# A change to a kernel

A Trainium2 kernel in raw Bass. Each change is traced through the code before it is run; then its result is given, and at the end why.

## The inputs

From the reference program:

~~~python
D_MODEL = 1024
BATCH = 1
SEQ = 256
DEPTH = 2
N_A_LAYERS = DEPTH // 2
N_B_LAYERS = DEPTH - N_A_LAYERS
EPS = 1e-6
N_ADA = 6
MLSTM_HEADS = 4
MLSTM_QK_DIM = D_MODEL // (2 * MLSTM_HEADS)
MLSTM_V_DIM = D_MODEL // MLSTM_HEADS
MLSTM_CHUNK = 64
GATE_SOFTCAP = 15.0
MLSTM_QK_W = MLSTM_HEADS * MLSTM_QK_DIM
MLSTM_V_W = MLSTM_HEADS * MLSTM_V_DIM
MLSTM_PROJ = 2 * MLSTM_QK_W + MLSTM_V_W + D_MODEL + 2 * MLSTM_HEADS
FOX_HEADS = 8
FOX_HEAD_DIM = D_MODEL // FOX_HEADS
Q_BLOCK = 128
PEER_HEADS = 8
PEER_KEYS = 128
PEER_EXPERTS = PEER_KEYS * PEER_KEYS
PEER_QUERY_DIM = 256
PEER_HALF = PEER_QUERY_DIM // 2
PEER_TOPK = 16
PEER_TOKEN_CHUNK = 128
kernel_name = "yoco_mlstm_fox_peer_adaln"
F32 = jnp.float32
_drawn_inputs = setup_inputs
def setup_inputs(seed: int = 0) -> dict:
    key = jax.random.key(seed)
    ks = jax.random.split(key, 26)
    D = D_MODEL
    s = D ** -0.5
    def nrm(k, shape, scale):
        return jax.random.normal(k, shape, F32) * scale
    def gain(k, shape):
        return 1.0 + 0.02 * jax.random.normal(k, shape, F32)
    return {
        "x": nrm(ks[0], (BATCH, SEQ, D), 1.0),
        "c": nrm(ks[1], (BATCH, D), 1.0),
        "ada_w": nrm(ks[2], (DEPTH, D, N_ADA * D), s),
        "ada_b": nrm(ks[3], (DEPTH, N_ADA * D), 0.02),
        "mix_norm": gain(ks[4], (DEPTH, D)),
        "ffn_norm": gain(ks[5], (DEPTH, D)),
        "a_w_in": nrm(ks[6], (N_A_LAYERS, D, MLSTM_PROJ), s),
        "a_b_i": nrm(ks[7], (N_A_LAYERS, MLSTM_HEADS), 0.1),
        "a_b_f": 3.0 + 3.0 * jax.random.uniform(ks[8], (N_A_LAYERS, MLSTM_HEADS), F32),
        "a_h_norm": gain(ks[9], (N_A_LAYERS, D)),
        "a_w_out": nrm(ks[10], (N_A_LAYERS, D, D), s),
        "kv_ada_w": nrm(ks[11], (D, 2 * D), s),
        "kv_ada_b": nrm(ks[12], (2 * D,), 0.02),
        "kv_norm": gain(ks[13], (D,)),
        "kv_w": nrm(ks[14], (D, 2 * D + FOX_HEADS), s),
        "kv_b_f": 2.0 + 0.5 * jax.random.normal(ks[15], (FOX_HEADS,), F32),
        "kv_k_norm": gain(ks[16], (FOX_HEAD_DIM,)),
        "b_w_qo": nrm(ks[17], (N_B_LAYERS, D, 2 * D), s),
        "b_q_norm": gain(ks[18], (N_B_LAYERS, FOX_HEAD_DIM)),
        "b_w_out": nrm(ks[19], (N_B_LAYERS, D, D), s),
        "peer_wq": nrm(ks[20], (DEPTH, D, PEER_HEADS * PEER_QUERY_DIM), s),
        "peer_subkeys": nrm(ks[21], (DEPTH, 2, PEER_KEYS, PEER_HALF), PEER_HALF ** -0.5),
        "peer_u": nrm(ks[22], (DEPTH, PEER_EXPERTS, D), s),
        "peer_v": nrm(ks[23], (DEPTH, PEER_EXPERTS, D), PEER_HEADS ** -0.5),
    }
def setup_inputs(seed=0):
    import zlib
    import numpy as np
    out = dict(_drawn_inputs(seed))
    spreads = {}
    factors = {'a_b_i': 8.0,
     'a_h_norm': 3.208,
     'kv_ada_b': 4.393,
     'kv_norm': 6.573,
     'kv_k_norm': 7.718,
     'b_q_norm': 8.0}
    for name, (base, spread) in spreads.items():
        noise = np.random.default_rng([zlib.crc32(name.encode()), seed]).standard_normal(out[name].shape)
        drawn = base * np.exp(spread * noise) if base else spread * noise
        out[name] = __import__('jax').numpy.asarray(drawn.astype(out[name].dtype))
    for name, factor in factors.items():
        out[name] = (out[name] * factor).astype(out[name].dtype)
    return out
~~~

## The kernel

This version passes the check below. Parts that the changes do not touch are left out, as marked.

~~~python
from contextlib import ExitStack
import concourse.bass as bass
from concourse import mybir
F32 = mybir.dt.float32
F32R = mybir.dt.float32r
U32 = mybir.dt.uint32
ALU = mybir.AluOpType
ACT = mybir.ActivationFunctionType
AX = mybir.AxisListType
P = 128
D = 1024
DC = D // P
T = 256
G = T // P
# ... lines 15 to 17 left out
N_ADA = 6
ML_H = 4
# ... lines 20 to 22 left out
FX_H = 8
# ... lines 24 to 27 left out
PR_K = 16
PR_ROWS = 2 * PR_H
SEL = PR_H * PR_K
WCOLS = 512
MODS = 2 * N_ADA * DC + 2 * DC
def mod_col(layer, what):
    return (layer * N_ADA + what) * DC
SH1, SC1, G1, SH2, SC2, G2 = range(N_ADA)
KV_SH = 2 * N_ADA * DC
KV_SC = KV_SH + DC
MIX_NORM, FFN_NORM, KV_NORM, H_NORM, K_NORM, Q_NORM = 0, 2 * DC, 4 * DC, 5 * DC, 6 * DC, 6 * DC + 1
GAINS = 6 * DC + 2
class Count:
    def __init__(self):
        self.n = 0
    def up(self):
        self.n += 1
        return self.n
class Chip:
    def __init__(self, nc, ctx):
# ... lines 48 to 50 left out
        self.mod = sb("mod", [P, MODS])
# ... lines 52 to 54 left out
        self.cs = sb("silu_c", [P, DC])
# ... lines 56 to 60 left out
        self.bank = [ctx.enter_context(nc.psum_tensor(f"bank{k}", [P, 512], F32)) for k in range(8)]
# ... lines 62 to 72 left out
    def sem(self, name):
        self.sems.append(self.nc.alloc_semaphore(f"{self.tag}_{name}"))
        return self.sems[-1]
class AdaSum:
    WIDE = 2 * D
    def __init__(self, ph, chip, mats, slots=3):
        self.chip, self.mats, self.n_slots = chip, mats, slots
# ... lines 80 to 86 stand in the diff
            self.pieces += [(m, k, col, width) for k in range(DC) for col in range(0, cols, width)]
            self.last.append(len(self.pieces))
    def load(self, eng, first_piece=0, pieces=None):
        for n in range(first_piece, len(self.pieces))[:pieces]:
            m, k, col, width = self.pieces[n]
            if n >= self.n_slots:
                eng.wait_ge(self.added, n - self.n_slots + 1)
            w, first = self.mats[m][0:2]
# ... lines 95 to 101 stand in the diff
            factor = self.chip.cs[:, k:k + 1]
            eng.wait_ge(self.loaded[n % self.n_slots], 16 * (n // self.n_slots + 1))
            if k == 0:
                eng.tensor_scalar(dst, src, factor, None, ALU.mult).then_inc(self.added, 1)
            else:
                eng.wait_ge(self.added, n - self.mats[m][2] // width + 1)
                eng.scalar_tensor_tensor(out=dst, in0=src, scalar=factor, in1=dst, op0=ALU.mult, op1=ALU.add
                                         ).then_inc(self.added, 1)
    def pe(self, eng, ps):
        at = 0
        for m, (_, _, cols, _) in enumerate(self.mats):
            eng.wait_ge(self.added, self.last[m])
            for j in range(cols // P):
                mm = eng.matmul(ps[:, at:at + 1], self.acc[m][:, j * P:(j + 1) * P], self.chip.ones[:, 0:1],
# ... lines 116 to 122 stand in the diff
            n = cols // P
            eng.tensor_tensor(self.chip.mod[:, col:col + n], self.chip.mod[:, col:col + n], ps[:, at:at + n],
                              ALU.add).then_inc(done, 1)
            at += n
def adaln_vectors(nc, chip, a):
    with ExitStack() as ctx:
        ph = Phase(nc, ctx, "ada")
        ada = AdaSum(ph, chip, [(a["ada_w"][0], 0, 2 * D, mod_col(0, SH1))])
        cs = chip.cs
# ... lines 132 to 136 left out
        vec_ps, mod_done, gains_done, pool_step = (
            ph.sem(n) for n in ("vec_ps", "mod_done", "gains_done", "pool_step"))
        mps, bps, gps = chip.bank[0], chip.bank[1], chip.bank[2]
        block = ctx.enter_context(nc.Block())
        @block.sync
        def _(eng):
            eng.dma_start(cs[:, :], a["c"].rearrange("o (p k) -> (o p) k", k=DC)).then_inc(c_in, 16)
            ada.load(eng)
            eng.wait_ge(x_in, 16 * G)
        @block.scalar
        def _(eng):
# ... lines 148 to 155 left out
            for dst, src, at, n in rows:
                eng.dma_start(dst[at:at + n, :], src).then_inc(rows_in, 16)
# ... lines 158 to 160 left out
            eng.activation(sig[:, :], cs[:, :], ACT.Sigmoid).then_inc(sig_done, 1)
            eng.wait_ge(const_done, 4)
            eng.activation(chip.minus_ident_r[:, :], chip.ident[:, :], ACT.Copy, scale=-1.0)
            eng.activation(chip.iota_r[:, :], chip.iota[0:1, :], ACT.Copy)
            eng.activation(chip.ones_r[:, :], chip.ones[0:1, :], ACT.Copy)
            eng.wait_ge(vec_ps, 2)
            eng.activation(chip.gains[:, :], gps[:, 0:GAINS], ACT.Copy).then_inc(gains_done, 1)
# ... lines 168 to 176 left out
            eng.iota(chip.iota[:, :], [[1, P]], base=0, channel_multiplier=0,
                     allow_small_or_imprecise_dtypes=True).then_inc(const_done, 1)
        @block.vector
        def _(eng):
# ... lines 181 to 191 stand in the diff
            eng.wait_ge(const_done, 4)
            eng.wait_ge(rows_in, 16 * 8)
            eng.transpose(bps[:, 0:MODS], vb[:, :], chip.ident[0:MODS, 0:MODS]).then_inc(vec_ps, 1)
            eng.transpose(gps[:, 0:GAINS], vg[:, :], chip.ident[0:GAINS, 0:GAINS]).then_inc(vec_ps, 1)
            ada.pe(eng, mps)
class Norm:
    def __init__(self, ph, chip, shift, scale, gain, tag="", xhl=None, like=None):
        self.chip, self.shift, self.scale, self.gain, self.like = chip, shift, scale, gain, like
        self.xs = like.xs if like else ph.sb(f"xs{tag}", [P, G, D])
# ... lines 201 to 206 left out
        self.squared, self.scaled, self.turned, self.done = (
            ph.sem(f"norm_{n}{tag}") for n in ("squared", "scaled", "turned", "done"))
# ... lines 209 to 213 left out
    def act_hi(self, eng):
        split_hi(eng, self.xnT, self.xhl, self.done, self.hi)
    def dve_lo(self, eng):
        split_lo(eng, self.xnT, self.xhl, self.hi, self.lo)
    def dve(self, eng):
        n = Count()
        chip = self.chip
        eng.scalar_tensor_tensor(out=self.coef[:, :], in0=chip.mod[:, self.scale:self.scale + DC], scalar=1.0,
                                 in1=chip.gains[:, self.gain:self.gain + DC], op0=ALU.add, op1=ALU.mult
                                 ).then_inc(self.step, 1)
        eng.wait_ge(self.step, n.up())
        if not self.like:
            eng.wait_ge(self.squared, G)
            eng.tensor_scalar(self.ss[:, :], self.ss[:, :], 1.0 / D, EPS, ALU.mult, ALU.add).then_inc(self.mean, 1)
            eng.wait_ge(self.root, 1)
            for g in range(G):
                eng.tensor_scalar(self.xs[:, g, :], chip.x[:, g, :], self.ss[:, g:g + 1], None,
                                  ALU.mult).then_inc(self.scaled, 1)
        for c in range(DC):
            eng.wait_ge(self.turned, c // 2 + 1)
            at = (c % 2) * T
            eng.tensor_scalar(self.xnT[:, c, :], chip.bank[c // 2][:, at:at + T], self.coef[:, c:c + 1],
                              chip.mod[:, self.shift + c:self.shift + c + 1], ALU.mult, ALU.add
                              ).then_inc(self.done, 1)
# ... lines 238 to 240 left out
    def pe(self, eng):
        if not self.like:
            eng.wait_ge(self.scaled, G)
        turn_to_features(eng, self.chip, self.xs, self.turned)
def split_hi(eng, src, parts, ready, hi_done):
    for half in range(2):
        c = slice(half * DC // 2, (half + 1) * DC // 2)
        eng.wait_ge(ready, (half + 1) * DC // 2)
        eng.activation(parts[:, c, 0, :], src[:, c, :], ACT.Copy).then_inc(hi_done, 1)
def split_lo(eng, src, parts, hi_done, lo_done):
    for half in range(2):
        c = slice(half * DC // 2, (half + 1) * DC // 2)
        eng.wait_ge(hi_done, half + 1)
        eng.tensor_tensor(parts[:, c, 1, :], src[:, c, :], parts[:, c, 0, :].bitcast(F32), ALU.subtract
# ... lines 255 to 257 left out
def turn_to_features(eng, chip, src, turned):
    for c in range(DC):
        for g in range(G):
            at = (c % 2) * T + g * P
            mm = eng.transpose(chip.bank[c // 2][:, at:at + P], src[:, g, c * P:(c + 1) * P], chip.ident[:, :])
        if c % 2:
            mm.then_inc(turned, 1)
VECTOR = "vector"
class Project:
    SLOTS = 3
    def __init__(self, ph, blocks, tag="", slots=None):
        self.blocks = blocks
        self.slots = slots or [ph.sb(f"wst{tag}{k}", [P, DC, WCOLS]) for k in range(self.SLOTS)]
        self.loaded = [ph.sem(f"w_loaded{tag}{k}") for k in range(self.SLOTS)]
        self.done = ph.sem(f"projected{tag}")
        self.units, self.last = [], []
# ... lines 274 to 281 stand in the diff
            eng.dma_start(self.slots[b % self.SLOTS][:, :, 0:width],
                          w.rearrange(rows, p=P)[:, :, col:col + width]
                          ).then_inc(self.loaded[b % self.SLOTS], 16)
    def unit(self, eng, u, out, xT):
        b, n = self.units[u]
        _, _, width, fm = self.blocks[b]
        w = self.slots[b % self.SLOTS]
        eng.wait_ge(self.loaded[b % self.SLOTS], 16 * (b // self.SLOTS + 1))
        if fm == VECTOR:
            for c in range(DC):
                mm = eng.matmul(out[0:1, 0:width], xT[:, c:c + 1], w[:, c, 0:width],
                                start=(c == 0), stop=(c == DC - 1))
        elif fm:
# ... lines 295 to 299 left out
        else:
            for c in range(DC):
                mm = eng.matmul(out[:, 0:width], xT[:, c, n * P:(n + 1) * P], w[:, c, 0:width],
                                start=(c == 0), stop=(c == DC - 1))
        mm.then_inc(self.done, 1)
class SplitProject:
    def __init__(self, ph, blocks, slots=3):
        self.blocks, self.n_slots = blocks, slots
        self.slots = [ph.sb(f"wst{k}", [P, DC, WCOLS]) for k in range(slots)]
        self.wh = [ph.sb(f"w_hi{k}", [P, DC, T], F32R) for k in range(2)]
        self.wl = [ph.sb(f"w_lo{k}", [P, DC, T], F32R) for k in range(2)]
        self.loaded = [ph.sem(f"w_loaded{k}") for k in range(slots)]
        self.hi, self.lo, self.done = ph.sem("w_hi_done"), ph.sem("w_lo_done"), ph.sem("projected")
        self.units = 2 * len(blocks)
    def load(self, eng, first_block=0, blocks=None):
        for b in range(first_block, len(self.blocks))[:blocks]:
            w, col, _ = self.blocks[b]
            if b >= self.n_slots:
                eng.wait_ge(self.lo, 2 * (b - self.n_slots + 1))
            eng.dma_start(self.slots[b % self.n_slots][:, :, :],
                          w.rearrange("(c p) n -> p c n", p=P)[:, :, col:col + WCOLS]
                          ).then_inc(self.loaded[b % self.n_slots], 16)
    def source(self, u):
        return self.slots[u // 2 % self.n_slots][:, :, u % 2 * T:(u % 2 + 1) * T]
    def act(self, eng, u):
# ... lines 325 to 327 left out
        eng.wait_ge(self.loaded[b % self.n_slots], 16 * (b // self.n_slots + 1))
        if u >= 2:
            eng.wait_ge(self.done, u - 1)
        eng.activation(self.wh[u % 2][:, :, :], self.source(u), ACT.Copy).then_inc(self.hi, 1)
    def dve(self, eng, u):
        if u >= self.units:
            return
        eng.wait_ge(self.hi, u + 1)
        eng.tensor_tensor(self.wl[u % 2][:, :, :], self.source(u), self.wh[u % 2][:, :, :].bitcast(F32),
                          ALU.subtract).then_inc(self.lo, 1)
    def pe(self, eng, u, out, xhl):
        wh, wl = self.wh[u % 2], self.wl[u % 2]
        eng.wait_ge(self.lo, u + 1)
        for n in range(2):
            at = slice(n * P, (n + 1) * P)
            dst = out[:, n * T:(n + 1) * T]
            for c in range(DC):
                if self.blocks[u // 2][2]:
                    terms = ((wh[:, c, at], xhl[:, c, 0, :]), (wh[:, c, at], xhl[:, c, 1, :]),
                             (wl[:, c, at], xhl[:, c, 0, :]))
                else:
                    terms = ((xhl[:, c, 0, at], wh[:, c, :]), (xhl[:, c, 0, at], wl[:, c, :]),
                             (xhl[:, c, 1, at], wh[:, c, :]))
                for i, (lhsT, rhs) in enumerate(terms):
                    mm = eng.matmul(dst, lhsT, rhs, start=(c == 0 and i == 0), stop=(c == DC - 1 and i == 2))
        mm.then_inc(self.done, 1)
class Residual:
    def __init__(self, ph, chip, gate, banks, diag=None, row=None):
        self.chip, self.gate, self.banks = chip, gate, banks
# ... lines 357 to 365 left out
    def pe(self, eng):
        eng.wait_ge(self.diag_done, DC)
        for half in range(2):
            eng.matmul(self.banks[half][:, :], self.chip.ones[:, :], self.diag[:, half * 512:(half + 1) * 512],
                       start=True, stop=True).then_inc(self.spread, 1)
# ... lines 371 to 375 left out
    def dve_add(self, eng, pieces):
        n = Count()
        eng.wait_ge(self.row_done, 2)
        for wait, y, g, groups, col, width in pieces:
# ... lines 380 to 384 left out
            eng.wait_ge(self.step, n.up())
            x = self.chip.x[:, g:g + groups, col:col + width]
            eng.tensor_tensor(x, x, tmp, ALU.add).then_inc(self.step, 1)
            eng.wait_ge(self.step, n.up())
def mlstm(nc, chip, a):
    with ExitStack() as ctx:
        ph = Phase(nc, ctx, "ml")
        bank = chip.bank
# ... lines 393 to 395 left out
        GATES = 2 * qk + vw + D
        blocks = [(w, GATES, 2 * ML_H, None), (w, 0, WCOLS, True), (w, qk, WCOLS, True)]
        blocks += [(w, 2 * qk + n * WCOLS, WCOLS, False) for n in range(4)]
        blocks += [(a["a_w_out"][0], n * WCOLS, WCOLS, False) for n in range(2)]
        pj = Project(ph, blocks)
        pj.units = [(b, n) for b, n in pj.units if not (b == 0 and n == 1)]
        pj.last = [n - 1 for n in pj.last]
        U_Q, U_K, U_V, U_O, U_OUT = 1, 3, 5, 9, 13
# ... lines 404 to 422 left out
        res = Residual(ph, chip, mod_col(0, G1), [bank[2], bank[3]])
        ada = AdaSum(ph, chip, [(a["ada_w"][0], 2 * D, 4 * D, mod_col(0, G1))])
        mod_done = ph.sem("mod_done")
        b_in, bias_ready, const_done = ph.sem("b_in"), ph.sem("bias_ready"), ph.sem("const_done")
        pool_step, dve_step, act_step = ph.sem("pool_step"), ph.sem("dve_step"), ph.sem("act_step")
# ... lines 428 to 433 left out
        num_ps, num_done, y_done, turned, yT_done = (
            ph.sem(n) for n in ("num_ps", "num_done", "y_done", "turned", "yT_done"))
# ... lines 436 to 458 left out
        def _(eng):
            norm.pe(eng)
            eng.wait_ge(norm.done, DC)
            eng.wait_ge(pj.loaded[0], 16)
# ... lines 463 to 467 left out
            mm.then_inc(pj.done, 1)
# ... lines 469 to 474 left out
            for n, src in enumerate((ai, em)):
                for g in range(G):
                    at = (n * G + g) * ML_H
# ... lines 478 to 509 left out
            eng.wait_ge(y_done, G * ML_H)
# ... lines 511 to 516 left out
        def _(eng):
            norm.act(eng)
            eng.wait_ge(bias_ready, 2)
            eng.wait_ge(pj.done, 1)
# ... lines 521 to 525 left out
            eng.activation(soft[:, :], tf[:, :], ACT.Exp, scale=-CAP).then_inc(act_step, 1)
            eng.wait_ge(act_step, 1)
            eng.activation(soft[:, :], soft[:, :], ACT.Ln, bias=1.0).then_inc(logf_done, 1)
            for u in range(U_Q, U_OUT):
                eng.wait_ge(pj.done, u + 1)
                ps = unit_bank(u)
                if u < U_K:
                    i = 2 * (u - U_Q)
                    eng.activation(qT[:, i:i + 2, :], ps[:, :], ACT.Copy).then_inc(evac, 1)
                elif u < U_V:
                    i = 2 * (u - U_K)
                    eng.activation(kT[:, i:i + 2, :], ps[:, :], ACT.Copy).then_inc(evac, 1)
                elif u < U_O:
                    b, g = divmod(u - U_V, G)
                    eng.activation(vx[:, g, 2 * b:2 * b + 2, 0:ML_DV],
                                   ps[:, :].rearrange("p (h d) -> p h d", h=2), ACT.Copy).then_inc(evac, 1)
                else:
                    b, g = divmod(u - U_O, G)
                    eng.activation(so[:, g, b * WCOLS:(b + 1) * WCOLS], ps[:, :], ACT.Sigmoid).then_inc(evac, 1)
            eng.wait_ge(em_arg, 1)
            eng.activation(em[:, :], em[:, :], ACT.Exp, scale=-1.0).then_inc(em_done, 1)
            eng.wait_ge(cols_done, 2)
            def weights(h):
# ... lines 549 to 553 left out
                eng.activation(pw[k][:, 1, :], bank[(h % 2) * 4][:, P:T], ACT.Exp, bias=acol[:, 0, h:h + 1],
                               scale=-1.0)
                eng.activation(pw[k][:, 2, :], arg[k][:, 1, :], ACT.Exp, bias=acol[:, 1, h:h + 1]
                               ).then_inc(pw_done, 1)
            def take(h):
                for g in range(G):
                    ps = bank[(h % 2) * 4 + 2 + g]
# ... lines 561 to 564 left out
                    eng.activation(num[:, g, h, :], ps[:, 0:ML_DV + 1], ACT.Copy).then_inc(num_done, 1)
# ... lines 566 to 570 left out
            for c in range(DC):
                eng.wait_ge(turned, c // 2 + 1)
                at = (c % 2) * T
                eng.activation(yT[:, c, :], bank[c // 2][:, at:at + T], ACT.Copy,
                               scale=chip.gains[:, H_NORM + c:H_NORM + c + 1]).then_inc(yT_done, 1)
            res.act(eng)
        @block.vector
        def _(eng):
# ... lines 579 to 586 left out
            eng.wait_ge(dve_step, n.up())
            eng.wait_ge(tanh_done, 1)
            eng.scalar_tensor_tensor(out=ai[:, :], in0=ti[:, :], scalar=CAP, in1=B[:, :], op0=ALU.mult,
                                     op1=ALU.subtract).then_inc(dve_step, 1)
            eng.wait_ge(dve_step, n.up())
            eng.tensor_tensor_scan(M[:, :], chip_ones(chip, ML_H), ai[:, :], 0.0, ALU.mult, ALU.max
# ... lines 593 to 599 stand in the diff
            def args(h):
                k = h % 2
                if h >= 2:
                    eng.wait_ge(pw_done, h - 1)
# ... lines 604 to 614 left out
                                         scalar=ML_DK ** -0.5, in1=pw[k][:, :, :], op0=ALU.mult, op1=ALU.mult
                                         ).then_inc(sd_done, 1)
            for h in range(ML_H + 1):
                if h < ML_H:
# ... lines 619 to 625 stand in the diff
            d = num[:, :, :, ML_DV:ML_DV + 1].rearrange("p g h o -> p g (h o)")
            eng.scalar_tensor_tensor(out=den[:, :, :], in0=d, scalar=-1.0, in1=d, op0=ALU.mult,
                                     op1=ALU.max).then_inc(dve_step, 1)
            eng.wait_ge(dve_step, n.up())
            eng.tensor_tensor(den[:, :, :], den[:, :, :], ecol[:, :, :], ALU.max).then_inc(dve_step, 1)
            eng.wait_ge(dve_step, n.up())
            eng.reciprocal(den[:, :, :], den[:, :, :]).then_inc(dve_step, 1)
            eng.wait_ge(dve_step, n.up())
            eng.tensor_tensor(rr[:, :, :], ssq[:, :, :], den[:, :, :], ALU.mult).then_inc(dve_step, 1)
            eng.wait_ge(dve_step, n.up())
            eng.tensor_tensor(rr[:, :, :], rr[:, :, :], den[:, :, :], ALU.mult).then_inc(dve_step, 1)
            eng.wait_ge(dve_step, n.up())
            eng.tensor_scalar(rr[:, :, :], rr[:, :, :], 1.0 / ML_DV, EPS, ALU.mult, ALU.add).then_inc(mean_done, 1)
            eng.wait_ge(root_done, 1)
            eng.tensor_tensor(rr[:, :, :], rr[:, :, :], den[:, :, :], ALU.mult).then_inc(dve_step, 1)
            eng.wait_ge(dve_step, n.up())
            for g in range(G):
                for h in range(ML_H):
                    cols = slice(h * ML_DV, (h + 1) * ML_DV)
                    eng.scalar_tensor_tensor(out=y[:, g, cols], in0=num[:, g, h, 0:ML_DV], scalar=rr[:, g, h:h + 1],
                                             in1=so[:, g, cols], op0=ALU.mult, op1=ALU.mult).then_inc(y_done, 1)
            res.dve_add(eng, [(lambda n=n: eng.wait_ge(pj.done, U_OUT + n + 1), bank[4 + n][:, :], n % G, 1,
                               n // G * WCOLS, WCOLS) for n in range(2 * G)])
def chip_ones(chip, rows):
    return chip.ones[0:rows, 0:1].to_broadcast([rows, T])
def fox(nc, chip, a):
    with ExitStack() as ctx:
        ph = Phase(nc, ctx, "fx")
        bank = chip.bank
        xhl = ph.sb("xhl", [P, DC, 2, T], F32R)
        norm_kv = Norm(ph, chip, KV_SH, KV_SC, KV_NORM, "kv", xhl=xhl)
        norm_q = Norm(ph, chip, mod_col(1, SH1), mod_col(1, SC1), MIX_NORM + DC, "q", xhl=xhl, like=norm_kv)
        wk, wq = a["kv_w"], a["b_w_qo"][0]
        wf = ph.sb("wf", [P, DC, FX_H])
        blocks = [(wk, 0, True), (wk, WCOLS, True), (wk, D, False), (wk, D + WCOLS, False),
                  (wq, 0, True), (wq, WCOLS, True), (wq, D, False), (wq, D + WCOLS, False),
# ... lines 662 to 668 stand in the diff
        so = ph.sb("so", [P, G, D])
        y = norm_kv.xs
        yT = norm_kv.xnT
        bf = ph.sb("bf", [FX_H, 1])
        az, lf, mn = (ph.sb(n, [FX_H, T]) for n in ("az", "lf", "mn"))
        F3 = ph.sb("F3", [FX_H, 3, P])
        F = ph.sb("F", [FX_H, T])
        Fcol = ph.sb("Fcol", [P, G, FX_H])
        sel = ph.sb("sel", [FX_H, FX_H, P])
# ... lines 678 to 686 left out
        nmax = ph.sb("nmax", [P, FX_H, G])
        rsum = ph.sb("rsum", [P, FX_H, G])
        res = Residual(ph, chip, mod_col(1, G1), [bank[2], bank[3]], diag=so[:, 0, :], row=so[:, 1, :])
        f_ps, mod_done = ph.sem("f_ps"), ph.sem("mod_done")
        yT_hi, yT_lo = ph.sem("yT_hi"), ph.sem("yT_lo")
        b_in, const_done, pool_step, dve_step, act_step = (
            ph.sem(n) for n in ("b_in", "const_done", "pool_step", "dve_step", "act_step"))
# ... lines 694 to 699 left out
        row_ps, bias_done, score_ps, lg_done, max_done, pr_done, pT_ps, pT_done, att_ps, y_done = (
            ph.sem(n) for n in ("row_ps", "bias_done", "score_ps", "lg_done", "max_done", "pr_done",
                                "pT_ps", "pT_done", "att_ps", "y_done"))
        turned, yT_done = ph.sem("turned"), ph.sem("yT_done")
        block = ctx.enter_context(nc.Block())
        head_units = list(range(U_K, U_V)) + list(range(U_Q, U_O))
        plain_units = list(range(U_V, U_Q)) + list(range(U_O, U_OUT))
# ... lines 707 to 722 left out
        def _(eng):
            pj.load(eng, 0, 1)
            eng.dma_start(bf[:, :], a["kv_b_f"].rearrange("(h o) -> h o", o=1)).then_inc(b_in, 16)
# ... lines 726 to 734 stand in the diff
            eng.memset(mask[:, :, :], 0.0).then_inc(pool_step, 1)
            eng.wait_ge(pool_step, 2)
            eng.affine_select(out=sel[:, :, :], in_=sel[:, :, :], compare_op=ALU.not_equal, fill=1.0, base=0,
                              pattern=[[-1, FX_H], [0, P]], channel_multiplier=1).then_inc(const_done, 1)
# ... lines 739 to 748 left out
        def _(eng):
            norm_kv.pe(eng)
            eng.wait_ge(norm_kv.done, DC)
            eng.wait_ge(b_in, 32)
            for c in range(DC):
                mm = eng.matmul(bank[0][0:FX_H, 0:T], wf[:, c, :], norm_kv.xnT[:, c, :],
# ... lines 755 to 781 left out
            eng.wait_ge(evac, U_Q - U_V)
# ... lines 783 to 815 left out
            def attend(h):
# ... lines 817 to 819 left out
                if h >= 2:
                    eng.wait_ge(y_done, G * (h - 1))
# ... lines 822 to 826 left out
            for h in range(FX_H + 2):
                if h < FX_H:
                    scores(h)
                if 1 <= h <= FX_H:
                    turn(h - 1)
# ... lines 832 to 843 stand in the diff
            pj.act(eng, 0)
            pj.act(eng, 1)
            norm_kv.act_hi(eng)
            eng.wait_ge(f_ps, 1)
            eng.wait_ge(b_in, 32)
            eng.activation(az[:, :], bank[0][0:FX_H, 0:T], ACT.Abs, bias=bf[:, 0:1]).then_inc(act_step, 1)
            eng.wait_ge(act_step, 1)
            eng.activation(az[:, :], az[:, :], ACT.Exp, scale=-1.0).then_inc(act_step, 1)
            eng.wait_ge(act_step, 2)
            eng.activation(az[:, :], az[:, :], ACT.Ln, bias=1.0).then_inc(logf_done, 1)
            for u in range(U_K, U_OUT):
                if u == U_Q:
                    norm_q.act_hi(eng)
                pj.act(eng, u + 2)
                eng.wait_ge(pj.done, u + 1)
                ps = unit_bank(u)
                if u in head_units:
# ... lines 861 to 863 left out
                    eng.activation(sq[i % 2][:, :, :], ps[:, :], ACT.Square).then_inc(sq_done, 1)
                elif u < U_Q:
                    cols = slice((u - U_V) * T, (u - U_V + 1) * T)
                    eng.activation(v[:, :, cols], ps[:, :].rearrange("p (g d) -> p g d", g=G), ACT.Copy
# ... lines 868 to 872 left out
                if u - 2 in head_units:
# ... lines 874 to 877 left out
                    eng.activation(rb[i % 2][:, :], bank[7][:, :], ACT.Copy).then_inc(rb_done, 1)
# ... lines 879 to 887 left out
            def take(h):
# ... lines 889 to 892 left out
                eng.activation(pT[k][:, :], bank[k * 4 + 2][:, 0:3 * P], ACT.Copy).then_inc(pT_done, 1)
# ... lines 894 to 898 left out
            for c in range(DC):
                eng.wait_ge(turned, c // 2 + 1)
                at = (c % 2) * T
                eng.activation(yT[:, c, :], bank[c // 2][:, at:at + T], ACT.Copy).then_inc(yT_done, 1)
# ... lines 903 to 907 left out
        def _(eng):
# ... lines 909 to 919 left out
            eng.wait_ge(dve_step, n.up())
            eng.tensor_tensor_scan(F[:, :], chip_ones(chip, FX_H), lf[:, :], 0.0, ALU.mult, ALU.add
                                   ).then_inc(dve_step, 1)
            eng.wait_ge(dve_step, n.up())
            eng.tensor_copy(F3[:, 0, :], F[:, 0:P])
            eng.tensor_copy(F3[:, 1:3, :], F[:, :].rearrange("h (g t) -> h g t", g=G)).then_inc(F_done, 1)
            def rms_diag(i):
                k = i % 2
                eng.wait_ge(ss_ps, i + 1)
                eng.tensor_scalar(rcol[k][:, :], bank[3][:, 0:4], 1.0 / FX_D, EPS, ALU.mult, ALU.add
# ... lines 930 to 936 left out
            def normalise(i):
                u = head_units[i]
                gain, dst, at = (K_NORM, kT, 2 * (u - U_K)) if u < U_V else (Q_NORM, qT, 2 * (u - U_Q))
                eng.wait_ge(rb_done, i + 1)
                eng.scalar_tensor_tensor(out=dst[:, at:at + 2, :],
# ... lines 942 to 945 left out
            for u in range(U_K, U_OUT):
                if u == U_Q:
                    norm_q.dve(eng)
                    norm_q.dve_lo(eng)
                pj.dve(eng, u + 2)
                if u - 1 in head_units:
# ... lines 952 to 958 stand in the diff
            def logits(h):
                k = h % 2
                ps, sc = bank[k * 4], bank[k * 4 + 1]
                eng.wait_ge(row_ps, h + 1)
                eng.scalar_tensor_tensor(out=bias[k][:, 0, :], in0=ps[:, 0:P], scalar=Fcol[:, 0, h:h + 1],
                                         in1=mask[:, 0, :], op0=ALU.subtract, op1=ALU.add).then_inc(bias_done, 1)
                eng.scalar_tensor_tensor(out=bias[k][:, 1:3, :], in0=ps[:, P:3 * P].rearrange("p (a s) -> p a s", a=2),
                                         scalar=Fcol[:, 1, h:h + 1], in1=mask[:, 1:3, :],
                                         op0=ALU.subtract, op1=ALU.add).then_inc(bias_done, 1)
# ... lines 968 to 978 left out
            def gate(h):
# ... lines 980 to 983 left out
                eng.wait_ge(dve_step, n.up())
                for g in range(G):
                    eng.scalar_tensor_tensor(out=y[:, g, cols], in0=bank[k * 4 + 3][:, g * FX_D:(g + 1) * FX_D],
                                             scalar=rsum[:, h, g:g + 1], in1=so[:, g, cols],
                                             op0=ALU.mult, op1=ALU.mult).then_inc(y_done, 1)
            for h in range(FX_H + 2):
                if h < FX_H:
# ... lines 991 to 1004 stand in the diff
        self.i = ph.sb("i", [P, G, SEL], F32R)
        self.jT = ph.sb("jT", [SEL, T])
        self.gT = ph.sb("gT", [SEL, T])
def peer_route(nc, chip, a, layer, st):
    with ExitStack() as ctx:
        ph = Phase(nc, ctx, f"rt{layer}")
        bank = chip.bank
        norm = Norm(ph, chip, mod_col(layer, SH2), mod_col(layer, SC2), FFN_NORM + layer * DC)
# ... lines 1013 to 1020 stand in the diff
        skT = ph.sb("skT", [P, 2, PR_KEYS])
        qT = [ph.sb(f"qT{k}", [P, 2, T]) for k in range(3)]
        sc = ph.sb("sc", [P, G, PR_ROWS, PR_KEYS])
# ... lines 1024 to 1036 left out
        row = ph.sb("row", [1, vectors * WCOLS]) if vectors else None
        row_done, vec_ps = ph.sem("row_done"), ph.sem("vec_ps")
        sk_in, sk_ps, sk_done = ph.sem("sk_in"), ph.sem("sk_ps"), ph.sem("sk_done")
        hi_done, lo_done, dve_step = ph.sem("hi_done"), ph.sem("lo_done"), ph.sem("dve_step")
        eq_done, key_done = ph.sem("eq_done"), ph.sem("key_done")
        q_done, sc_ps, sc_done = ph.sem("q_done"), ph.sem("sc_ps"), ph.sem("sc_done")
        diff_done, exp_done, sel_done, turned, taken = (
            ph.sem(n) for n in ("diff_done", "exp_done", "sel_done", "turned", "taken"))
        block = ctx.enter_context(nc.Block())
# ... lines 1046 to 1052 stand in the diff
            eng.wait_ge(hi_done, 1)
# ... lines 1054 to 1059 stand in the diff
                        cell = eq[:, g, half, :, :, :]
                        keys = topf[:, g, 4 * b:4 * b + 4, :].rearrange("p (h two) k -> p h two k", two=2)[:, :, half, :]
                        eng.tensor_tensor(cell, cell, keys.unsqueeze(2).to_broadcast([P, 2, PR_K, PR_K]), ALU.mult
                                          ).then_inc(key_done, 1)
            eng.wait_ge(lo_done, 1)
        @block.tensor
        def _(eng):
# ... lines 1067 to 1071 left out
            eng.wait_ge(norm.done, DC)
            eng.wait_ge(sk_done, 1)
            def queries(u):
                if u >= 4:
                    eng.wait_ge(q_done, u - 3)
                pj.unit(eng, u, bank[4 + u % 4], norm.xnT)
            def scores(u):
# ... lines 1079 to 1081 left out
                for g in range(G):
                    for half in range(2):
                        at = (2 * g + half) * P
                        mm = eng.matmul(bank[u % 4][:, at:at + P], qT[u % 3][:, half, g * P:(g + 1) * P],
# ... lines 1086 to 1093 left out
            if vectors:
                for u in range(vectors):
                    if u >= 2:
                        eng.wait_ge(row_done, u - 1)
                    pj.unit(eng, VEC + u, bank[4 + u % 2], chip.cs)
                eng.wait_ge(row_done, vectors)
                for j in range(4 * vectors):
# ... lines 1101 to 1106 stand in the diff
                    mm = eng.transpose(bank[g][:, n * P:(n + 1) * P], src, chip.ident[:, :])
                mm.then_inc(turned, 1)
        @block.scalar
        def _(eng):
            norm.act(eng)
            eng.wait_ge(sk_ps, 1)
            eng.activation(skT[:, :, :], bank[4][:, 0:2 * P], ACT.Copy).then_inc(sk_done, 1)
            eng.wait_ge(norm.done, DC)
            eng.activation(st.xhl[:, :, 0, :], norm.xnT[:, :, :], ACT.Copy).then_inc(hi_done, 1)
            def take_q(u):
                eng.wait_ge(pj.done, u + 1)
                if u >= 3:
                    eng.wait_ge(sc_ps, u - 2)
                eng.activation(qT[u % 3][:, :, :], bank[4 + u % 4][:, :], ACT.Copy).then_inc(q_done, 1)
            def take_s(u):
                eng.wait_ge(sc_ps, u + 1)
                eng.activation(sc[:, :, 2 * u:2 * u + 2, :], bank[u % 4][:, :].rearrange("p (g r k) -> p g r k", g=G, r=2),
                               ACT.Copy).then_inc(sc_done, 1)
            for u in range(PR_H + 1):
                if u < PR_H:
# ... lines 1127 to 1132 stand in the diff
                               ).then_inc(row_done, 1)
            for b in range(4):
                eng.wait_ge(diff_done, b + 1)
                cell = gate[:, :, 2 * b * PR_K:2 * (b + 1) * PR_K]
                eng.activation(cell, cell, ACT.Exp).then_inc(exp_done, 1)
            for g in range(G):
                eng.wait_ge(turned, g + 1)
                for n, dst in enumerate((st.jT, st.gT)):
                    eng.activation(dst[:, g * P:(g + 1) * P], bank[g][:, n * P:(n + 1) * P], ACT.Copy
                                   ).then_inc(taken, 1)
                eng.activation(st.i[:, g, :], key[:, g, 0, :], ACT.Copy).then_inc(taken, 1)
            eng.wait_ge(taken, 3 * G)
        @block.vector
        def _(eng):
            n = Count()
            norm.dve(eng)
            def top16(rows):
                for values, out, _, _ in rows:
                    eng.max(out[..., 0:8], values).then_inc(dve_step, 1)
                    n.up()
                first = n.n - len(rows)
                for k, (values, out, index, spare) in enumerate(rows):
                    eng.wait_ge(dve_step, first + k + 1)
# ... lines 1156 to 1158 left out
                for k, (_, out, _, spare) in enumerate(rows):
                    eng.wait_ge(dve_step, first + len(rows) + k + 1)
                    eng.max(out[..., 8:16], spare).then_inc(dve_step, 1)
                    n.up()
                for k, (_, out, index, spare) in enumerate(rows):
                    eng.wait_ge(dve_step, first + 2 * len(rows) + k + 1)
# ... lines 1165 to 1175 left out
            def best_pairs(b):
# ... lines 1177 to 1197 left out
                eng.wait_ge(dve_step, n.up())
# ... lines 1199 to 1208 left out
            def take_keys(b):
                for g in range(G):
                    for half in range(2):
                        eng.wait_ge(key_done, 4 * b + 2 * g + half + 1)
                        eng.tensor_reduce(key[:, g, half, 2 * b * PR_K:2 * (b + 1) * PR_K].rearrange("p (h k) -> p h k", h=2),
                                          eq[:, g, half, :, :, :], AX.X, ALU.add).then_inc(dve_step, 1)
                        n.up()
# ... lines 1216 to 1224 left out
            eng.tensor_reduce(gs, gv, AX.X, ALU.add).then_inc(dve_step, 1)
            eng.wait_ge(dve_step, n.up())
            eng.reciprocal(gs, gs).then_inc(dve_step, 1)
            eng.wait_ge(dve_step, n.up())
            eng.tensor_tensor(gv, gv, gs.unsqueeze(2).to_broadcast([P, G * PR_H, PR_K]), ALU.mult
                              ).then_inc(dve_step, 1)
            n.up()
            take_keys(3)
            eng.wait_ge(dve_step, n.n)
# ... lines 1234 to 1244 stand in the diff
    TOK = 4
    HOT = 4
    with ExitStack() as ctx:
        ph = Phase(nc, ctx, f"ex{layer}")
        bank = chip.bank
        act = ph.sb("act", [P, TILES, T])
        stream = [ph.sb(f"stream{k}", [P, D]) for k in range(SLOTS)]
        hi = [ph.sb(f"hi{k}", [P, D], F32R) for k in range(2)]
        lo = [ph.sb(f"lo{k}", [P, D], F32R) for k in range(2)]
# ... lines 1254 to 1257 left out
        res = Residual(ph, chip, mod_col(layer, G2), [bank[4], bank[5]], diag=stream[0], row=stream[1])
        loaded = [ph.sem(f"loaded{k}") for k in range(SLOTS)]
# ... lines 1260 to 1270 left out
        def tiles(eng, body, ahead=None, skip=0):
            if ahead:
                ahead(0, 0)
            first = skip
# ... lines 1275 to 1290 left out
        def _(eng):
            def load_u(t, k):
                eng.wait_ge(slot_free, t + 1)
                eng.dma_start(stream[k][:, :], a["peer_u"][layer][bass.ds(t * P, P), :]).then_inc(loaded[k], 16)
            def load_v(t, k):
                eng.wait_ge(slot_free, t + (TILES + 1))
                eng.dma_start(stream[k][:, :], a["peer_v"][layer][bass.ds(t * P, P), :]).then_inc(loaded[k], 16)
# ... lines 1298 to 1300 left out
        def _(eng):
            eng.sem_inc(slot_free, SLOTS)
            def turn(t, k):
                p = k % 2
                eng.wait_ge(loaded[k], (t - k) * (16 // SLOTS) + 16)
                for half in range(2):
                    eng.wait_ge(half_free, t * 2 + (half + 1))
                    for c in range(4):
                        col = half * 512 + c * P
# ... lines 1310 to 1312 left out
            def dots(t, k):
# ... lines 1314 to 1317 left out
                for c in range(DC):
                    col = slice(c * P, (c + 1) * P)
# ... lines 1320 to 1373 left out
        def _(eng):
# ... lines 1375 to 1389 left out
            def parts(t, k):
                p = k % 2
                eng.wait_ge(loaded[k], (t - k) * (16 // SLOTS) + (16 + 16 * TILES // SLOTS))
                eng.wait_ge(v_free, t + 1)
                eng.activation(whi[p][:, :], act[:, bass.ds(t, 1), :], ACT.Copy).then_inc(wparts, 1)
                for half in range(2):
                    cols = slice(half * 512, (half + 1) * 512)
                    eng.activation(hi[p][:, cols], stream[k][:, cols], ACT.Copy).then_inc(vhi, 1)
            def hot(q, k):
# ... lines 1399 to 1401 left out
                eng.activation(oj[k][:, :, :], oj[k][:, :, :], ACT.Relu, bias=1.0, scale=-1.0).then_inc(oj_done, 1)
# ... lines 1403 to 1420 left out
        def _(eng):
# ... lines 1422 to 1444 left out
            def apply(q, k):
                eng.wait_ge(gate_ps, q + 3)
                eng.sem_inc(hot_free, 1)
                cell = act[:, :, bass.ds(q * TOK, TOK)]
# ... lines 1449 to 1478 left out
            res.dve_add(eng, [(lambda: eng.wait_ge(v_free, TILES + 2), bank[2 * g + half][:, :], g, 1,
# ... lines 1480 to 1491 left out
        chip = Chip(nc, ctx)
# ... lines 1493 to 1520 left out
~~~

## The check

Each version is built for the chip and then run in the instruction-level simulator with its race detector on. The run must end, and the outputs must be finite and agree with the reference within bounds. A version can fail by a data race, a semaphore race, a deadlock, NaN or inf, wrong values, a read of memory that it has not written, or a refusal by the build. The simulator fills memory that was never written with NaN and refuses most reads of bytes that still belong to an earlier tile.

## Change 1, to the kernel above

~~~diff
--- before.py
+++ after.py
@@ -80,7 +80,7 @@
         self.slots = [ph.sb(f"ada_w{k}", [P, self.WIDE]) for k in range(self.n_slots)]
         self.acc = [ph.sb(f"ada_acc{m}", [P, cols]) for m, (_, _, cols, _) in enumerate(mats)]
         self.loaded = [ph.sem(f"ada_loaded{k}") for k in range(self.n_slots)]
-        self.added, self.reduced = ph.sem("ada_added"), ph.sem("ada_reduced")
+        self.scaled, self.added, self.reduced = (ph.sem(f"ada_{n}") for n in ("scaled", "added", "reduced"))
         self.pieces, self.last = [], []
         for m, (_, _, cols, _) in enumerate(mats):
             width = min(self.WIDE, cols)
@@ -95,7 +95,23 @@
             eng.dma_start(self.slots[n % self.n_slots][:, 0:width],
                           w.rearrange("(p k) n -> p k n", k=DC)[:, k, first + col:first + col + width]
                           ).then_inc(self.loaded[n % self.n_slots], 16)
-    def dve(self, eng, first_piece=0, pieces=None):
+    def act_scale(self, eng, first_piece=0, pieces=None):
+        for n in range(first_piece, len(self.pieces))[:pieces]:
+            m, k, col, width = self.pieces[n]
+            eng.wait_ge(self.loaded[n % self.n_slots], 16 * (n // self.n_slots + 1))
+            cell = self.slots[n % self.n_slots][:, 0:width]
+            eng.activation(cell, cell, ACT.Copy, scale=self.chip.cs[:, k:k + 1]).then_inc(self.scaled, 1)
+    def pool_add(self, eng, first_piece=0, pieces=None):
+        for n in range(first_piece, len(self.pieces))[:pieces]:
+            m, k, col, width = self.pieces[n]
+            src, dst = self.slots[n % self.n_slots][:, 0:width], self.acc[m][:, col:col + width]
+            eng.wait_ge(self.scaled, n + 1)
+            if k == 0:
+                eng.tensor_copy(dst, src).then_inc(self.added, 1)
+            else:
+                eng.wait_ge(self.added, n - self.mats[m][2] // width + 1)
+                eng.tensor_tensor(dst, dst, src, ALU.add).then_inc(self.added, 1)
+    def add(self, eng, first_piece=0, pieces=None):
         for n in range(first_piece, len(self.pieces))[:pieces]:
             m, k, col, width = self.pieces[n]
             src, dst = self.slots[n % self.n_slots][:, 0:width], self.acc[m][:, col:col + width]
@@ -116,7 +132,7 @@
                                 start=True, stop=True)
                 at += 1
         mm.then_inc(self.reduced, 1)
-    def dve_finish(self, eng, ps, done):
+    def finish(self, eng, ps, done):
         eng.wait_ge(self.reduced, 1)
         at = 0
         for _, _, cols, col in self.mats:
@@ -181,11 +197,11 @@
             eng.wait_ge(sig_done, 1)
             eng.tensor_tensor(cs[:, :], cs[:, :], sig[:, :], ALU.mult).then_inc(cs_done, 1)
             eng.wait_ge(cs_done, 1)
-            ada.dve(eng)
+            ada.add(eng)
             eng.wait_ge(vec_ps, 1)
             eng.tensor_copy(chip.mod[:, :], bps[:, 0:MODS]).then_inc(mod_done, 1)
             eng.wait_ge(mod_done, 1)
-            ada.dve_finish(eng, mps, mod_done)
+            ada.finish(eng, mps, mod_done)
             eng.wait_ge(mod_done, 2)
         @block.tensor
         def _(eng):
@@ -274,8 +290,9 @@
         for b, (_, _, width, fm) in enumerate(blocks):
             self.units += [(b, n) for n in range(1 if fm == VECTOR else width // T if fm else G)]
             self.last.append(len(self.units))
-    def load(self, eng):
-        for b, (w, col, width, fm) in enumerate(self.blocks):
+    def load(self, eng, first_block=0, blocks=None):
+        for b in range(first_block, len(self.blocks))[:blocks]:
+            w, col, width, fm = self.blocks[b]
             if b >= self.SLOTS:
                 eng.wait_ge(self.done, self.last[b - self.SLOTS])
             rows = "(p c) n -> p c n" if fm == VECTOR else "(c p) n -> p c n"
@@ -593,7 +610,7 @@
                                    ).then_inc(dve_step, 1)
             eng.wait_ge(dve_step, n.up())
             eng.tensor_tensor(em[:, :], B[:, :], M[:, :], ALU.add).then_inc(em_arg, 1)
-            ada.dve(eng)
+            ada.add(eng)
             eng.wait_ge(cols_ps, 1)
             eng.tensor_copy(acol[:, :, :], bank[4][:, 0:G * ML_H]).then_inc(cols_done, 1)
             eng.tensor_copy(ecol[:, :, :], bank[4][:, G * ML_H:2 * G * ML_H]).then_inc(cols_done, 1)
@@ -619,7 +636,7 @@
                     args(h)
                 if h >= 1:
                     weigh(h - 1)
-            ada.dve_finish(eng, bank[4], mod_done)
+            ada.finish(eng, bank[4], mod_done)
             eng.wait_ge(mod_done, 1)
             res.dve_diag(eng)
             eng.wait_ge(num_done, G * ML_H)
@@ -662,7 +679,7 @@
                   (a["b_w_out"][0], 0, False), (a["b_w_out"][0], WCOLS, False)]
         pj = SplitProject(ph, blocks, slots=2)
         U_K, U_V, U_Q, U_O, U_OUT = 0, 4, 8, 12, 16
-        ada = AdaSum(ph, chip, [(a["ada_w"][1], 2 * D, 4 * D, mod_col(1, G1))], slots=2)
+        ada = AdaSum(ph, chip, [(a["ada_w"][1], 4 * D, 2 * D, mod_col(1, SC2))], slots=2)
         kT = ph.sb("kT", [P, FX_H, T])
         qT = ph.sb("qT", [P, FX_H, T])
         v = ph.sb("v", [P, G, D])
@@ -726,9 +743,10 @@
             eng.dma_start(wf[:, :, :], wk.rearrange("(c p) n -> p c n", p=P)[:, :, 2 * D:2 * D + FX_H]
                           ).then_inc(b_in, 16)
             pj.load(eng, 1, 1)
-            for b in range(2, len(blocks)):
-                ada.load(eng, 2 * (b - 2), 2)
+            pj.load(eng, 2, 2)
+            for b in range(4, len(blocks)):
                 pj.load(eng, b, 1)
+                ada.load(eng, 2 * (b - 4), 2)
         @block.gpsimd
         def _(eng):
             eng.memset(sel[:, :, :], 0.0).then_inc(pool_step, 1)
@@ -832,12 +850,13 @@
                 if h >= 2:
                     attend(h - 2)
             eng.wait_ge(y_done, G * FX_H)
-            ada.pe(eng, bank[4])
             turn_to_features(eng, chip, y, turned)
             eng.wait_ge(yT_lo, 2)
             for n in range(4):
                 pj.pe(eng, U_OUT + n, bank[4 + n], xhl)
-            res.pe(eng)
+                if n == 0:
+                    res.pe(eng)
+                    ada.pe(eng, bank[0])
         @block.scalar
         def _(eng):
             norm_kv.act(eng)
@@ -952,7 +971,8 @@
                     rms_diag(head_units.index(u - 1))
                 if u - 2 in head_units:
                     normalise(head_units.index(u - 2))
-                ada.dve(eng, u, 1)
+                if u >= U_Q:
+                    ada.add(eng, u - U_Q, 1)
             eng.wait_ge(cols_ps, 1)
             eng.tensor_copy(Fcol[:, :, :], bank[0][:, 0:G * FX_H]).then_inc(cols_done, 1)
             eng.wait_ge(cols_done, 1)
@@ -991,14 +1011,15 @@
                     logits(h)
                 if h >= 2:
                     gate(h - 2)
-            ada.dve_finish(eng, bank[4], mod_done)
-            eng.wait_ge(mod_done, 1)
+            eng.wait_ge(y_done, G * FX_H)
             res.dve_diag(eng)
             split_lo(eng, yT, xhl, yT_hi, yT_lo)
             pj.dve(eng, U_OUT + 2)
             pj.dve(eng, U_OUT + 3)
             res.dve_add(eng, [(lambda n=n: eng.wait_ge(pj.done, U_OUT + n + 1), bank[4 + n][:, :], 0, G, n * T, T)
                               for n in range(4)])
+            ada.finish(eng, bank[0], mod_done)
+            eng.wait_ge(mod_done, 1)
 class PeerState:
     def __init__(self, ph):
         self.xhl = ph.sb("xhl", [P, DC, 2, T], F32R)
@@ -1013,8 +1034,10 @@
         blocks = [(a["peer_wq"][layer], n * WCOLS, WCOLS, True) for n in range(4)]
         VEC = 8
         if layer == 0:
-            blocks += [(m, n * WCOLS, WCOLS, VECTOR) for m in (a["ada_w"][1], a["kv_ada_w"])
-                       for n in range(2 * D // WCOLS)]
+            blocks += [(a["ada_w"][1], n * WCOLS, WCOLS, VECTOR) for n in range(2 * D // WCOLS)]
+            ada = AdaSum(ph, chip, [(a["kv_ada_w"], 0, 2 * D, KV_SH),
+                                    (a["ada_w"][1], 2 * D, 2 * D, mod_col(1, G1))], slots=2)
+            mod_done = ph.sem("mod_done")
         pj = Project(ph, blocks)
         vectors = len(pj.units) - VEC
         sk = ph.sb("sk", [PR_KEYS, 2, P])
@@ -1046,7 +1069,13 @@
         @block.sync
         def _(eng):
             eng.dma_start(sk[:, :, :], a["peer_subkeys"][layer].rearrange("h k d -> k h d")).then_inc(sk_in, 16)
-            pj.load(eng)
+            pj.load(eng, 0, pj.SLOTS)
+            for b in range(pj.SLOTS, len(blocks)):
+                if vectors:
+                    ada.load(eng, 3 * (b - pj.SLOTS), 3)
+                pj.load(eng, b, 1)
+            if vectors:
+                ada.load(eng, 3 * (len(blocks) - pj.SLOTS))
         @block.gpsimd
         def _(eng):
             norm.pool(eng)
@@ -1054,6 +1083,8 @@
             eng.tensor_tensor(st.xhl[:, :, 1, :], norm.xnT[:, :, :], st.xhl[:, :, 0, :].bitcast(F32), ALU.subtract
                               ).then_inc(lo_done, 1)
             for b in range(4):
+                if vectors:
+                    ada.pool_add(eng, 4 * b, 4)
                 for g in range(G):
                     for half in range(2):
                         eng.wait_ge(eq_done, 4 * b + 2 * g + half + 1)
@@ -1101,6 +1132,7 @@
                     mm = eng.matmul(bank[6][:, j:j + 1], row[0:1, j * P:(j + 1) * P], chip.ones[0:1, 0:1],
                                     start=True, stop=True)
                 mm.then_inc(vec_ps, 1)
+                ada.pe(eng, bank[7])
             eng.wait_ge(sel_done, 1)
             for g in range(G):
                 for n, src in enumerate((key[:, g, 1, :], gate[:, g, :])):
@@ -1127,6 +1159,8 @@
                     take_q(u)
                 if u >= 1:
                     take_s(u - 1)
+                    if vectors:
+                        ada.act_scale(eng, 2 * (u - 1), 2)
             for u in range(vectors):
                 eng.wait_ge(pj.done, VEC + u + 1)
                 eng.activation(row[0:1, u * WCOLS:(u + 1) * WCOLS], bank[4 + u % 2][0:1, :], ACT.Copy
@@ -1234,11 +1268,11 @@
             eng.sem_inc(sel_done, 1)
             if vectors:
                 eng.wait_ge(vec_ps, 1)
-                for at, first in ((0, mod_col(1, SH1)), (2 * DC, KV_SH)):
-                    later = chip.mod[:, first:first + 2 * DC]
-                    eng.tensor_tensor(later, later, bank[6][:, at:at + 2 * DC], ALU.add).then_inc(dve_step, 1)
-                    n.up()
-                eng.wait_ge(dve_step, n.n)
+                later = chip.mod[:, mod_col(1, SH1):mod_col(1, SH1) + 2 * DC]
+                eng.tensor_tensor(later, later, bank[6][:, 0:2 * DC], ALU.add).then_inc(dve_step, 1)
+                eng.wait_ge(dve_step, n.up())
+                ada.finish(eng, bank[7], mod_done)
+                eng.wait_ge(mod_done, 2)
 def peer_experts(nc, chip, a, layer, st):
     TILES = PR_EXPERTS // P
     SLOTS = 4
~~~

### Trace

**Step 1, the hunks in order.**
- AdaSum gets a `scaled` semaphore. New `act_scale` multiplies a slot in place, new `pool_add` sums slots into `acc`, and `dve` and `dve_finish` become `add` and `finish`.
- `adaln_vectors` and `mlstm` only take the new names.
- `Project.load` gains a block range.
- In `fox`, the AdaSum shrinks to columns 4D..6D for `mod_col(1, SC2)`. The DMA order changes, `res.pe` and `ada.pe` move after the first output unit (bank 0 instead of bank 4), the adds start at `U_Q`, and `finish` goes last, with a new `y_done` wait before `res.dve_diag`.
- In `peer_route` layer 0, the VECTOR blocks drop from 8 to 4. A two-matrix AdaSum (2 slots) is loaded by sync, scaled by scalar, added by gpsimd, reduced by PE into bank 7 and finished by vector.

**Step 2, is every modulation column still produced once, before use?** For layer 1, `ada_w[1]` columns 0..2D give SH1 and SC1 through `row` and bank 6: `4 * vectors` = 16 columns, and vector reads `bank[6][:, 0:2 * DC]`, also 16. Columns 2D..4D are G1 and SH2, written at `mod_col(1, G1)`. Columns 4D..6D are SC2 and G2, written in fox at `mod_col(1, SC2)`. `kv_ada_w` goes to `KV_SH` and the adjacent `KV_SC`. Fox reads KV_*, SH1, SC1 and G1, all from the routing phase. SC2 and G2 are first needed in the layer 1 PEER phases. Complete, with no column added twice.

**Step 3, piece arithmetic in routing.** Each matrix has cols 2048 and width 2048, so 8 pieces each, 16 in all, `last` = [8, 16]. `act_scale(eng, 2 * (u - 1), 2)` for u = 1..8 covers 0..15. `pool_add(eng, 4 * b, 4)` for b = 0..3 covers 0..15. Sync loads 0..14 in five groups of three (b = 3..7), then `3 * (8 - 3)` = 15. Pool's wait for k > 0 is `added >= n`, which orders the read of `dst` after the preceding add. At n = 8, k is 0 and the copy goes to `acc[1]`, with nothing earlier there. All counts agree.

**Step 4, can a slot be overwritten early?** Piece n waits `added >= n - 1`, so the add of piece n-2, the slot's last user, is complete. That add waited `scaled >= n - 1`, which covers the in-place activation. The activation waits its slot's `loaded` at 16, 32 and so on, and each slot has its own semaphore, with the next load gated by the previous use. The DMA page warns about two in-flight DMAs sharing a semaphore; that cannot arise here.

**Step 5, do the four queues of routing block one another?**
- First trip: pieces 0 and 1 load freely; piece 2 needs added 1. At u = 1 scalar scales 0 and 1, and pool adds 0. Block 3 then needs `done >= 2`.
- u = 3: scalar needs pieces 4 and 5. Piece 5 needs added 4, exactly what pool's b = 0 provides.
- Middle, u = 4: piece 6 sits behind block 4 (`done >= 4`, met since `take_q(4)` waited for 5) and needs added 5. That is pool b = 1, after `eq_done` 4. By then scalar has finished `take_s(3)`, so heads 0 to 3 are available and the first pair group covers heads 0 and 1.
- u = 6: piece 10 needs added 9, hence `eq_done` 8, the second group, heads 2 and 3. Heads 0..5 are out.
- u = 7: piece 12 lies behind block 6, which needs `done >= 8`; `take_q(7)` already waited for that.
- u = 8, last: piece 14 needs added 13, hence `eq_done` 12, heads 4 and 5, all out. Piece 15 lies behind block 7, which needs `done >= last[4]` = 9. Unit 8 is the first VECTOR unit, with no `row_done` wait, so PE reaches it.

The vector engine's call order for `top16` and `best_pairs` is left out. If every head had to be ranked before the first `eq_done`, the u = 4 point would stall. The printed per-group counters `diff_done` and `key_done`, and the single trailing `take_keys(3)`, fit a group-wise order, but no printed line proves it.

**Step 6, bank 7 and the tail of routing.** Is bank 7 still being read when `ada.pe(eng, bank[7])` starts? Its last query is unit 7, copied by `take_q(7)`. PE has passed `row_done >= vectors`, incremented by scalar after the whole query loop; the activations complete in FIFO order there, so the copy is over. `ada.pe` waits added 8 and 16. The following transposes use banks 0 and 1. Vector reads bank 7 after `reduced`, then waits `mod_done` 2, one per matrix. No collision.

**Step 7, operand legality and layer 1.** In `pool_add` gpsimd touches only SBUF float32 tiles, so its lack of PSUM access is not met. The Copy activation with a per-partition `scale` is a form the Trainium skill's ScalarE page gives: scale may be a `[128,1]` pointer. `chip.cs` was finished in the first phase. For layer 1 `ada` is undefined, yet every use is under `if vectors`, including `ada.pe` and the finish.

**Step 8, fox loading.** One matrix, 8 pieces, added at u = 8..15. Sync: block 4, pieces 0 and 1; block 5, pieces 2 and 3 (added 1, 2, from u = 8, 9); block 6, whose unit 12 is first split by vector at u = 10. Since u = 9's add precedes that, block 6 is reachable. Pieces 4 and 5 need added 3 and 4 (u = 10, 11), ahead of block 7's unit 14 at u = 12. Pieces 6 and 7 need 5 and 6 (u = 12, 13), ahead of block 8's unit 16 at u = 14. For b = 8 and 9 the piece slice is empty. It runs through.

**Step 9, fox's moved tail.** `res` keeps its diagonal in `so[:, 0, :]`, which gate operations read; the new `eng.wait_ge(y_done, G * FX_H)` covers that. `res.pe` writes banks 2 and 3 and `ada.pe` bank 0, both holding transposes until copied to `yT`. PE passed `yT_lo >= 2`, which needs both `yT_hi` steps, hence all 8 `yT_done`, so these reads are finished. `res.pe` waits `diag_done`, issued by vector before `split_lo`, so no loop forms. Units 17 to 19 need splits whose scalar waits are at most `done` 18; unit 17 needs `lo` 18, reached within the main loop. Scalar's order around `res.act` is left out; either order works, since `spread` depends only on unit 16 and the diagonal. Vector's `finish` reads bank 0 after `reduced`, while output units use banks 4 to 7.

**Step 10, space.** Fox loses 8 KiB. Routing layer 0 gains 32 KiB (two 8 KiB slots, two 8 KiB accumulators) and loses 8 KiB of `row`. Lines 1024 to 1036 hide other buffers, so the total cannot be formed; it is a residual risk.

**Step 11, weighing.** No printed line yields a fault. The residual risks are the SBUF total in routing and the unseen ranking order. The riskiest new access is the DMA refilling a slot that scalar rewrites in place and gpsimd reads, closed by `eng.wait_ge(self.added, n - self.n_slots + 1)` together with `eng.wait_ge(self.scaled, n + 1)`. The forecast is a pass.

Verdict before the run: it passes the check (chance of passing: 80 in 100).

### Result

The version passed the check.

## Why change 1 passed

A near version was refused by the build:

~~~text
ValueError: I-923: Engine Pool is invalid for TensorScalarPtr instruction. Must be DVE. A scalar_tensor_tensor runs only on the Vector engine (DVE), and the compiler refuses the program. Use nc.vector.scalar_tensor_tensor
  line 1514, in program: peer_route(nc, chip, a, layer, st)
  line 1062, in peer_route: @block.gpsimd
  line 1070, in _: ada.add(eng, 4 * b, 4)
  line 108, in add: eng.scalar_tensor_tensor(out=dst, in0=src, scalar=factor, in1=dst, op0=ALU.mult, op1=ALU.add
~~~

From that version to this one (the hunks that bear on the fault; one other is left out):

~~~diff
--- before.py
+++ after.py
@@ -81,5 +81,5 @@
         self.acc = [ph.sb(f"ada_acc{m}", [P, cols]) for m, (_, _, cols, _) in enumerate(mats)]
         self.loaded = [ph.sem(f"ada_loaded{k}") for k in range(self.n_slots)]
-        self.added, self.reduced = ph.sem("ada_added"), ph.sem("ada_reduced")
+        self.scaled, self.added, self.reduced = (ph.sem(f"ada_{n}") for n in ("scaled", "added", "reduced"))
         self.pieces, self.last = [], []
         for m, (_, _, cols, _) in enumerate(mats):
@@ -96,4 +96,20 @@
                           w.rearrange("(p k) n -> p k n", k=DC)[:, k, first + col:first + col + width]
                           ).then_inc(self.loaded[n % self.n_slots], 16)
+    def act_scale(self, eng, first_piece=0, pieces=None):
+        for n in range(first_piece, len(self.pieces))[:pieces]:
+            m, k, col, width = self.pieces[n]
+            eng.wait_ge(self.loaded[n % self.n_slots], 16 * (n // self.n_slots + 1))
+            cell = self.slots[n % self.n_slots][:, 0:width]
+            eng.activation(cell, cell, ACT.Copy, scale=self.chip.cs[:, k:k + 1]).then_inc(self.scaled, 1)
+    def pool_add(self, eng, first_piece=0, pieces=None):
+        for n in range(first_piece, len(self.pieces))[:pieces]:
+            m, k, col, width = self.pieces[n]
+            src, dst = self.slots[n % self.n_slots][:, 0:width], self.acc[m][:, col:col + width]
+            eng.wait_ge(self.scaled, n + 1)
+            if k == 0:
+                eng.tensor_copy(dst, src).then_inc(self.added, 1)
+            else:
+                eng.wait_ge(self.added, n - self.mats[m][2] // width + 1)
+                eng.tensor_tensor(dst, dst, src, ALU.add).then_inc(self.added, 1)
     def add(self, eng, first_piece=0, pieces=None):
         for n in range(first_piece, len(self.pieces))[:pieces]:
@@ -1068,5 +1085,5 @@
             for b in range(4):
                 if vectors:
-                    ada.add(eng, 4 * b, 4)
+                    ada.pool_add(eng, 4 * b, 4)
                 for g in range(G):
                     for half in range(2):
@@ -1143,4 +1160,6 @@
                 if u >= 1:
                     take_s(u - 1)
+                    if vectors:
+                        ada.act_scale(eng, 2 * (u - 1), 2)
             for u in range(vectors):
                 eng.wait_ge(pj.done, VEC + u + 1)
~~~

The easiest place to break was the accumulation on gpsimd in `peer_route`. The loop that the vector queue runs, `add`, uses `scalar_tensor_tensor(out=dst, in0=src, scalar=factor, in1=dst, ...)` for every piece with k > 0. The near version called it on gpsimd as `ada.add(eng, 4 * b, 4)`, and the build refused it: "Engine Pool is invalid for TensorScalarPtr instruction. Must be DVE." That rule comes from the message.

Here the call is `ada.pool_add(eng, 4 * b, 4)`. It issues only `tensor_copy` for k = 0 and `tensor_tensor(dst, dst, src, ALU.add)` otherwise. The multiplication moves to scalar, in place in the slot: `eng.activation(cell, cell, ACT.Copy, scale=self.chip.cs[:, k:k + 1])`.

The split adds a hand-over, which `eng.wait_ge(self.scaled, n + 1)` orders. A refill of the slot waits `added >= n - 1` with two slots, so the add of piece n-2 is complete first. Scalar covers 0 to 15 as 8 × 2 pieces and gpsimd as 4 × 4, matching the 16 pieces of two matrices.

In `adaln_vectors`, `mlstm` and `fox`, `ada.add(eng...)` stands in the vector block, where the same instruction is allowed.

The trace in hindsight. Steps 3, 4 and 7 decided it. Step 7 checked gpsimd's memory and scalar's pointer scale, but did not say why `add` could not run on gpsimd: `scalar_tensor_tensor` is refused there. Step 11 named the slot refill as the riskiest access; the near version's failure lay in that rule about which engine runs the instruction.

Step 5 leaned on the unseen order of `top16` and `best_pairs`, step 10 on unseen buffers, and step 9 on the unseen scalar tail. The pass settles that the space fits and that the queues drain in the simulator. It settles nothing about a chip run, which is not run.

To carry over. When a helper written for the vector queue is called from gpsimd, check each instruction in it for that engine; a `scalar_tensor_tensor` must stay on the vector queue, as the message advises, or be split, here into a scaled Copy on scalar and a `tensor_tensor` add, with a semaphore between them.
